# A change to a kernel

A Trainium2 kernel in raw Bass. Each change is traced through the code before it is run; then its result is given, and at the end why.

## The inputs

From the reference program:

~~~python
D_MODEL = 1024
BATCH = 1
SEQ = 1024
DEPTH = 1
DEC_BATCH = 1
DEC_SEQ = 64
PAST_LEN = 512
CHUNK = 64
HEAD_DIM = 64
A_HEADS = 8
A_KV = 2
IDX_HEADS = 4
IDX_DIM = 64
TOPK_MAX = 256
Q_BLOCK = 128
B_HEADS = 8
B_KV = 2
WINDOW = 128
W_CHUNKS = WINDOW // CHUNK
A_WIDTH = A_HEADS * HEAD_DIM
B_WIDTH = B_HEADS * HEAD_DIM
N_BUCKETS = 32
MAX_DISTANCE = 1024
EPS = 1e-6
NEG = -1e30
COL_NAMES = ('a_q', 'a_k', 'a_v', 'a_z', 'i_q', 'i_k', 'i_w', 'b_q', 'b_k', 'b_v', 'b_z', 'g_a', 'g_b')
COL_SIZES = (A_WIDTH, A_KV * HEAD_DIM, A_KV * HEAD_DIM, A_WIDTH, IDX_HEADS * IDX_DIM, IDX_DIM, IDX_HEADS,
             B_WIDTH, B_KV * HEAD_DIM, B_KV * HEAD_DIM, B_WIDTH, D_MODEL, D_MODEL)
IN_WIDTH = sum(COL_SIZES)
kernel_name = 'hybrid_dsa_swa_stream_step'
_drawn_inputs = setup_inputs
def setup_inputs(seed: int = 0) -> dict:
    key = jax.random.key(seed)
    ks = jax.random.split(key, 22)
    f32 = jnp.float32
    def nrm(k, shape, s=1.0):
        return s * jax.random.normal(k, shape, f32)
    wc = min(WINDOW, PAST_LEN)
    return {
        'x_prompt': nrm(ks[0], (BATCH, SEQ, D_MODEL)),
        'x_sample': nrm(ks[1], (DEC_BATCH, DEC_SEQ, D_MODEL)),
        'cache_a_k': nrm(ks[2], (DEPTH, DEC_BATCH, PAST_LEN, A_KV, HEAD_DIM)),
        'cache_a_v': nrm(ks[3], (DEPTH, DEC_BATCH, PAST_LEN, A_KV, HEAD_DIM)),
        'cache_a_ik': nrm(ks[4], (DEPTH, DEC_BATCH, PAST_LEN, IDX_DIM)),
        'cache_b_k': nrm(ks[5], (DEPTH, DEC_BATCH, wc, B_KV, HEAD_DIM)),
        'cache_b_v': nrm(ks[6], (DEPTH, DEC_BATCH, wc, B_KV, HEAD_DIM)),
        'c_prompt': nrm(ks[7], (BATCH, D_MODEL)),
        'c_sample': nrm(ks[8], (DEC_BATCH, D_MODEL)),
        'norm_g': 1.0 + nrm(ks[9], (DEPTH, D_MODEL), 0.05),
        'w_ada': nrm(ks[10], (DEPTH, D_MODEL, 3 * D_MODEL), 0.5 * D_MODEL ** -0.5),
        'b_ada': nrm(ks[11], (DEPTH, 3 * D_MODEL), 0.01),
        'w_in': nrm(ks[12], (DEPTH, D_MODEL, IN_WIDTH), D_MODEL ** -0.5),
        'a_q_norm': 1.0 + nrm(ks[13], (DEPTH, HEAD_DIM), 0.05),
        'a_k_norm': 1.0 + nrm(ks[14], (DEPTH, HEAD_DIM), 0.05),
        'b_q_norm': 1.0 + nrm(ks[15], (DEPTH, HEAD_DIM), 0.05),
        'b_k_norm': 1.0 + nrm(ks[16], (DEPTH, HEAD_DIM), 0.05),
        'b_sinks': nrm(ks[17], (DEPTH, B_HEADS)),
        'rel_bias': nrm(ks[18], (N_BUCKETS, A_HEADS + B_HEADS), 0.5),
        'w_oa': nrm(ks[19], (DEPTH, A_WIDTH, D_MODEL), A_WIDTH ** -0.5),
        'w_ob': nrm(ks[20], (DEPTH, B_WIDTH, D_MODEL), B_WIDTH ** -0.5),
        'w_out': nrm(ks[21], (DEPTH, D_MODEL, D_MODEL), D_MODEL ** -0.5),
    }
def setup_inputs(seed=0):
    import zlib
    import numpy as np
    out = dict(_drawn_inputs(seed))
    spreads = {}
    factors = {'cache_a_k': 5.068,
     'cache_a_v': 3.998,
     'cache_a_ik': 4.492,
     'b_ada': 4.099,
     'a_q_norm': 8.0,
     'b_q_norm': 43.38,
     'b_sinks': 64.0,
     'rel_bias': 6.302}
    for name, (base, spread) in spreads.items():
        noise = np.random.default_rng([zlib.crc32(name.encode()), seed]).standard_normal(out[name].shape)
        drawn = base * np.exp(spread * noise) if base else spread * noise
        out[name] = jnp.asarray(drawn.astype(out[name].dtype))
    for name, factor in factors.items():
        out[name] = (out[name] * factor).astype(out[name].dtype)
    return out
~~~

## The kernel

This version passes the check below. Parts that the changes do not touch are left out, as marked.

~~~python
import concourse.bass as bass
from concourse import mybir
from contextlib import ExitStack
F32 = mybir.dt.float32
F32R = mybir.dt.float32r
BF16 = mybir.dt.bfloat16
I32 = mybir.dt.int32
ALU = mybir.AluOpType
ACT = mybir.ActivationFunctionType
AX = mybir.AxisListType
D = 1024
KD = D // 128
SEQ, DEC, PAST, WIN = 1024, 64, 512, 128
TOK = SEQ + DEC
NT = SEQ // 128 + 1
SAMPLE = NT - 1
# ... lines 17 to 25 left out
BIAS_L = 1151
# ... lines 27 to 34 left out
def build_program(nc, t):
    ctx = ExitStack()
    with ctx:
        def at(name, shape, dt, offset):
            return nc.alloc_sbuf_tensor_at(name, shape, dt, offset=SBUF0 + offset)
        def sem(name):
            return ctx.enter_context(nc.semaphore(name))
# ... lines 42 to 44 left out
        HH = at("HH", [128, KD, TOK], F32R, 0)
        HL = at("HL", [128, KD, TOK], F32R, 34816)
        WB = 69632
# ... lines 48 to 50 left out
        XB = WB + 65536 + 8192
        XT = at("XT", [128, KD, TOK], F32, XB)
        IQT = at("IQT", [128, 4, TOK], F32R, XB)
        IKT = at("IKT", [128, 2, SEQ], F32R, XB + 17408)
        IKTS = at("IKTS", [128, 2, PAST + DEC], F32R, XB + 25600)
        STG2 = at("STG2", [128, 2, CW], F32, XB + 30208)
        STG = at("STG", [128, 3, CW], F32, XB)
        ZS = at("ZS", [128, 2, 384], F32, XB + 6144)
        ZC = at("ZC", [128, 2, 384], F32, XB + 9216)
        TD = at("TD", [DEC, 2, 4, 128], F32, XB + 6144)
        TD1 = at("TD1", [128, KD, CW], F32, WB + 16384)
        HS = at("HS", [128, KD, 128], F32R, XB + 20352)
        MASK = at("MASK", [128, 5184], BF16, XB + 24448)
        SCB = XB + 34816
# ... lines 65 to 68 left out
        WADA = [[at(f"WADA{f}_{k}", [128, D], F32, 34816 * (k // 4) + 17408 * f + 4096 * (k % 4)) for k in range(KD)]
# ... lines 70 to 76 left out
        WGATE = [at(f"WGATE{i}", [128, D], F32, XB + 12288 + 4096 * i) for i in range(2)]
        GSB = at("GSB", [128, D // 4], F32, XB + 20480)
        off = [SM]
        def small(name, shape, dt=F32):
# ... lines 81 to 109 left out
        NM = small("NM", [128, 2, 8])
        DEN = small("DEN", [128, 2, 8])
# ... lines 112 to 120 left out
        RYQ = at("RYQ", [128, NT * 20], F32, XB + 23552)
        assert SBUF0 + off[0] + 9792 + 720 <= 229344, off[0]
        BTA = at("BTA", [128, 8, TOK], F32, 0)
        BTB = at("BTB", [128, 8, TOK], F32, 34816)[:, :, 384:640]
# ... lines 125 to 129 left out
        BTAP = at("BTAP", [128, 4, PAST + DEC], F32, 23552)
        BTBP = at("BTBP", [128, 4, WIN + DEC], F32, 121856)
        IDP = at("IDP", [128, 2, DEC], BF16, XB + 22528)
        RAWB = at("RAWB", [128, 8, 264], F32, 108544)
        RAWB0 = at("RAWB0", [128, 8, TOK], F32, 34816)[:, :, 896:1028]
        NSINKP = at("NSINKP", [128, 4], F32, XB + 22816)
        CORNER = at("CORNER", [128, 8, CHUNK], F32, XB + 18432)
        P0 = at("P0", [128, 8, 132], F32, SCB)
        BT0 = at("BT0", [128, 8, 128], F32, SCB + 4224)
        PT0 = [at(f"PTS{i}", [128, 256], F32, SCB + 8320 + 1024 * i) for i in range(3)]
        BB0 = at("BB0", [128, 8, 128], F32, SCB + 11392)
        VA0 = at("VA0", [128, 128], F32, SCB + 16384)
        VB0 = at("VB0", [128, 128], F32, SCB + 17920)
        KTBS = at("KTBS", [128, 2, WIN + DEC], F32R, 116992)
        VA = at("VA", [128, 8, TOK], F32, 34816)[:, :, 640:768]
        VAS = at("VAS", [128, 5, 128], F32, 124928)
        VB = at("VB", [128, 8, TOK], F32, 34816)[:, :, 768:896]
        VBS = at("VBS", [128, 2, 128], F32, 132608)
# ... lines 148 to 153 stand in the diff
        RDT = at("RDT", [8, 2, 128], F32, SCB + 16896)
        PT = [at("PT0", [128, 1024], F32, SCB + 8192), at("PT1", [128, 1024], F32, SCB + 12288),
              at("PT2", [128, 1024], F32, XB + 18432)]
        ATS = at("ATS", [128, 2, 4, 128], F32, off[0])
        CK = at("CK", [128, 5, 128], F32, off[0] + 8192)
        ZH = at("ZH", [128, KD, TOK], F32R, 0)
        ZL = at("ZL", [128, KD, TOK], F32R, 34816)
        MH = at("MH", [128, KD, TOK], F32R, 69632)
        ML = at("ML", [128, KD, TOK], F32R, 104448)
        ZST = [at(f"ZST{g}", [128, KD, GROUPS[g][1]], F32, (WB, WB + 12288, 98304)[g]) for g in range(3)]
        WOH = [at("WOH0", [128, KD, 128], F32R, 135168), at("WOH1", [128, KD, 128], F32R, XB)]
        WOL = [at("WOL0", [128, KD, 128], F32R, 139264), at("WOL1", [128, KD, 128], F32R, XB + 4096)]
        ORAW = at("ORAW", [128, 2, KD, 128], F32, XB + 8192)
        GT = at("GT", [128, 3, 2, 384], F32, XB + 16384)
        TM = at("TM", [128, 2, 3, 384], F32, XB + 25600)
# ... lines 169 to 177 left out
        URAW = [at(f"URAW{i}", [128, KD, YW], F32, XB + 8192 * i) for i in range(2)]
# ... lines 179 to 186 left out
        YDEC = [YITEMS.index((c, SAMPLE)) for c in range(NYC)]
        snat = nc.dram_tensor("snat", [TOK, NAT_W], F32).ap()
        gz = nc.dram_tensor("gz", [3 * D, TOK], F32).ap()
        rdd = nc.dram_tensor("rdd", [2 * NT, 8, 128], F32).ap()
        attd = nc.dram_tensor("attd", [D, TOK], F32).ap()
        btad = nc.dram_tensor("btad", [128, 8, 1024], F32).ap()
        btbd = nc.dram_tensor("btbd", [128, 8, 256], F32).ap()
# ... lines 194 to 202 left out
        wada_in = [[sem(f"wada_in{f}_{k}") for k in range(KD)] for f in range(2)]
# ... lines 204 to 243 left out
        mask_done = sem("mask_done")
        piece_pe = sem("piece_pe")
        piece_ev = sem("piece_ev")
        nat_copied = sem("nat_copied")
        z_pool = sem("z_pool")
        stg2_out = [sem(f"stg2_out{i}") for i in range(2)]
        stg_out = [sem(f"stg_out{i}") for i in range(3)]
        corner_set = sem("corner_set")
        corner_out = sem("corner_out")
        kva_in = sem("kva_in")
        kvb_in = sem("kvb_in")
        kvc_in = sem("kvc_in")
# ... lines 256 to 261 stand in the diff
        rms_ready = sem("rms_ready")
        xg_ready = sem("xg_ready")
        xn4_ready = sem("xn4_ready")
        split_hi = sem("split_hi")
        k_out = [sem(f"k_out{i}") for i in range(2)]
        copy_out = sem("copy_out")
        qk_pe = sem("qk_pe")
        min_done = sem("min_done")
        exp_done = sem("exp_done")
        tr_pe = sem("tr_pe")
        tev_dve = sem("tev_dve")
        tev_act = sem("tev_act")
        pv_pe = sem("pv_pe")
# ... lines 275 to 282 left out
        az_hi = sem("az_hi")
# ... lines 284 to 303 left out
        for tt in range(2, NT):
            SOFF[tt] = o
            o += keys_of(tt)
        MOFF = {}
        o = 0
        for tt in range(NT):
            MOFF[tt] = o
            o += keys_of(tt)
        PARTS = [(0, 128), (128, 512), (512, TOK)]
# ... lines 313 to 318 left out
        CHUNKS = [("idx", 0, IDX_W)]
# ... lines 320 to 323 left out
        PIECES = []
# ... lines 325 to 331 left out
        NP = len(PIECES)
        NF = NP - 4
        PEND = [len([1 for c, _, _ in PIECES if c <= e]) for e in range(NCH)]
        ZP = [p for p, (c, j, w) in enumerate(PIECES) if w[0] == "z"]
        GATE_AT = {ZP[j]: j for j in range(GK)}
        NAT0 = 4
        STG_Q = [p - NT for p in range(NP)]
# ... lines 339 to 354 left out
        HEADS = [4 * (i % 2) + i // 2 for i in range(8)]
        SPAIRS = [0, 2, 1, 3]
        UNITS = [(tt, br, h) for tt in range(NT) for br in range(2) for h in (SPAIRS if tt == SAMPLE else HEADS)]
        NU = len(UNITS)
        U8 = 16 * SAMPLE
        GEND = [max(u for u, x in enumerate(UNITS) if x[:2] == (g // 2, g % 2)) + 1 for g in range(2 * NT)]
# ... lines 361 to 364 left out
        def unit_keys(u):
            tt, br, _ = UNITS[u]
            return keys_b(tt) if br else keys_of(tt)
        def paired(u):
            return unit_keys(u) <= 256
        PSLOT = []
        for u in range(NU):
            PSLOT.append(PSLOT[-1] if paired(u) and u % 2 else len(set(PSLOT)))
        def obank(i, b):
            return bank(1 - i % 2 + 2 * b)
        def scores_of(u):
            b = 2 * (u % 2)
            if u >= NU - 4:
                return bank(b)
            if u < 16:
                return bank(2 + u % 2)
            if unit_keys(u) > 512:
                return PS[:, b:b + 2, :].rearrange("p b n -> p (b n)")
            return bank(b + u // 2 % 2)
        def scores_free(u):
            if u in (16, 18):
# ... lines 386 to 394 stand in the diff
            j, g = OPROJ[i]
            return j >= 4 and g == 0
        def p_col(u, b):
            return 128 * (b + (u % 2) * ((unit_keys(u) + 127) // 128) * paired(u))
        def slot_free(u):
            return 8 if PSLOT[u] == 9 else (max([v for v in range(u) if PSLOT[v] == PSLOT[u] - 3]) // 2 + 1) if PSLOT[u] >= 3 else 0
        RGX = (2 * SAMPLE - 1, 2 * SAMPLE, 2 * SAMPLE + 1)
        def ats(g):
            return ATX[:] if g == 2 * SAMPLE + 1 else ATS[:, g % 2, :, 0:rows_of(g // 2)]
        S0, S1 = -23, NU + 9
        TP = {s: [] for s in range(S0, S1)}
        for s in range(S0, S1):
            if 0 <= s - 3 < NU and not paired(s - 3):
                for j in range((unit_keys(s - 3) + 511) // 512):
                    TP[s].append(("P", s - 3, j))
            if 0 <= s - 4 < NU and paired(s - 4) and s % 2 == 0:
                TP[s].append(("P", s - 4, 0))
        for tt in range(NT):
            for n, x in enumerate((("K", tt, 0), ("Q", tt, 0), ("Q", tt, 1))):
                TP[16 * (tt - 1) + 9 + 2 * n if tt >= 2 else 5 + 2 * n if tt else n - 14].append(x)
        for i in range(5):
            TP[16 * (2 + i) + 6].append(("C", i, 0))
        for g in range(2 * NT):
            TP[GEND[g] + (4 if g in RGX else 3)].append(("R", g, 0))
        TQ = [(s, x) for s in range(S0, S1) for x in TP[s]]
        TIDX = {x: q for q, (_, x) in enumerate(TQ)}
# ... lines 421 to 430 left out
        ZT_AT = {U8 + 2 + g % 2 if g // 2 == SAMPLE else GEND[g] - 4: g for g in range(2 * NT)}
        def prep(s, after):
            return PREP0.get(s - after)
        def k_stores(tt):
            return tt // 2 + 1 + (tt >= SAMPLE - 1)
# ... lines 436 to 438 left out
        for q, (_, x) in enumerate(TQ):
            if split(x):
                EV.append("L")
            elif x[0] == "P" and unit_keys(x[1]) > 512:
                EV.append("SV"[x[2]])
            elif x[0] == "R" and x[1] in RGX:
                EV.append("V")
            else:
                EV.append("V" if EV.count("V") <= EV.count("S") else "S")
# ... lines 448 to 457 left out
        def split_parts(x):
            q = TIDX[x]
# ... lines 460 to 464 left out
            if x[0] == "Q":
                dst = (QTP if tt == SAMPLE else QT[tt % 2])[:, :, 4 * x[2]:4 * x[2] + 4, :]
                return [(dst[:, 0, :, :], dst[:, 1, :, :], src[:, :, 0:r])]
            if tt == SAMPLE:
                return [(dst[:, 0, c:c + r], dst[:, 1, c:c + r], src[:, br, 0:r])
                        for br, (dst, c) in enumerate(((KTAS, PAST), (KTBS, WIN)))]
            return [(KT[:, :, 0, tcols(tt)], KT[:, :, 1, tcols(tt)], src[:, 0:2, :])]
        def split_high(act, x):
            act.wait_ge(tr_pe, TIDX[x] + 1)
            if x == ("Q", 1, 0):
                act.wait_ge(lo_done, KD * NCH)
            if x[0] == "Q" and x[1] >= 2:
                act.wait_ge(qk_pe, 16 * (x[1] - 1))
            for high, _, src in split_parts(x):
                last = nc.scalar.copy(high, src)
            last.then_inc(split_hi, 1)
        def split_low(dve, x):
            dve.wait_ge(split_hi, EV[:TIDX[x] + 1].count("L"))
# ... lines 483 to 485 left out
        def last_t(u):
            return TIDX[("P", u - u % 2 * paired(u), (unit_keys(u) + 511) // 512 - 1)]
        def t_evac(eng, copy, x, done):
            q = TIDX[x]
            eng.wait_ge(tr_pe, q + 1)
            src = bank(4 + q % 3).rearrange("p (b n) -> p b n", b=4)
            if x[0] == "P":
                u, j = x[1], x[2]
                r, nk = 128, unit_keys(u) - 512 * j
                full, part = min(4, nk // 128), nk % 128 if nk < 512 else 0
                dst = pslot(u)[:, 512 * j:min(512 * (j + 1), 256 if u < 16 else 1024)].rearrange("p (b n) -> p b n", n=128)
                if slot_free(u):
                    eng.wait_ge(pv_pe, slot_free(u))
# ... lines 499 to 510 left out
            elif x[0] == "R" and x[1] in RGX:
# ... lines 512 to 515 left out
                if g // 2 == SAMPLE:
                    eng.wait_ge(qk_pe, U8)
# ... lines 518 to 525 left out
        def rsqrt_chain(link, out, ss, v, i, tmp, scale):
            link(nc.vector.tensor_scalar(v, ss, scale, EPS, ALU.mult, ALU.add))
            link(nc.vector.tensor_scalar(i, v.bitcast(I32), 1, None, ALU.arith_shift_right))
            link(nc.vector.tensor_scalar(i, i, -1.0, float(0x5F3759DF), ALU.mult, ALU.add))
            for step in range(3):
# ... lines 531 to 533 left out
                link(nc.vector.tensor_scalar(tmp, tmp, -0.5, 1.5, ALU.mult, ALU.add))
                link(nc.vector.tensor_tensor(out, y, tmp, ALU.mult))
        def token_scale(eng, k, a, b):
            for m0, m1, j in ((a, min(b, SEQ), 0), (SEQ, b, 1)):
                if m0 < m1:
                    x = XT[:, k, m0:m1]
                    if eng is nc.vector:
                        last = nc.vector.tensor_scalar(x, x, SCL[:, k, j:j + 1], MOD[:, k, j:j + 1], ALU.mult, ALU.add)
                    else:
                        last = nc.scalar.activation(x, x, ACT.Identity, scale=SCL[:, k, j:j + 1], bias=MOD[:, k, j:j + 1])
# ... lines 544 to 548 left out
        def _(sp):
            def raw_load(n):
# ... lines 551 to 555 left out
                _, c0, cw = CHUNKS[c]
# ... lines 557 to 616 left out
            def g_store(p):
                _, _, w = PIECES[p]
# ... lines 619 to 622 left out
            for p, (c, j, w) in enumerate(PIECES):
# ... lines 624 to 628 left out
                elif w[0] == "z":
                    sp.wait_ge(z_pool, ZP.index(p) + 1)
# ... lines 631 to 649 left out
                if c == NCH - 1 and j == 0:
                    sp.wait_ge(piece_pe, PEND[NCH - 2])
# ... lines 652 to 656 left out
                    for dst, src in ((t["pa_v"], snat[0:SEQ, 640:768]), (t["sa_v"], snat[SEQ:TOK, 640:768]),
                                     (t["pb_v"], snat[SEQ - WIN:SEQ, 1408:1536]),
                                     (t["sb_v"][0:WIN - DEC, :], t["cache_bv"][DEC:WIN, :]),
                                     (t["sb_v"][WIN - DEC:WIN, :], snat[SEQ:TOK, 1408:1536]),
# ... lines 661 to 678 left out
                if c == NCH - 1 and j == 6:
                    sp.wait_ge(xn4_ready, 1)
                    sp.dma_start(t["pa_k"][tcols(0), :], XX[0][:, 8:10, :]).then_inc(k_out[0], 16)
            sp.wait_ge(piece_pe, NF)
            vp = snat[0:SEQ, :].rearrange("(n p) c -> p n c", p=128)
            sp.dma_start(BTA[:, :, 768:1024], btad[:, :, 768:1024]).then_inc(kvc_in, 16)
# ... lines 685 to 701 left out
            for s in range(S0, S1):
                if s in (5, 9, 13, 17):
                    g_store(NF + s // 4 - 1)
                if s == 17:
                    sp.wait_ge(piece_pe, NP)
                    for dst, src in ((CK[:, 0:4, :], t["cache_ak"].rearrange("(n p) c -> p n c", p=128)), (CK[:, 4, :], t["cache_bk"]),
                                     (VAS[:, 0:4, :], t["cache_av"].rearrange("(n p) c -> p n c", p=128)),
                                     (VAS[0:DEC, 4, :], snat[SEQ:TOK, 640:768]),
                                     (VBS[:, 0, :], t["cache_bv"]), (VBS[0:DEC, 1, :], snat[SEQ:TOK, 1408:1536])):
                        sp.dma_start(dst, src).then_inc(rest_in, 16)
                if s == NU + 1:
                    sp.wait_ge(exp_done, NU)
                    g_load(0)
                if s in BT_AT:
                    tt = BT_AT[s]
                    if tt >= 3:
                        sp.wait_ge(min_done, 16 * (tt - 1) + 1)
                    sp.dma_start(BTA[:, :, 896 - 128 * tt:1024 - 128 * tt], btad[:, :, 896 - 128 * tt:1024 - 128 * tt]).then_inc(bta_in, 16)
# ... lines 720 to 723 left out
                if s in ZT_AT:
                    g = ZT_AT[s]
                    r = rows_of(g // 2)
                    if g == 2 * SAMPLE + 1:
                        sp.wait_ge(pv_pe, 8)
# ... lines 729 to 731 left out
                if s == U8 - 2:
                    sp.wait_ge(tr_pe, TIDX[("Q", SAMPLE, 1)] + 1)
                    sp.wait_ge(xn4_ready, NT)
                    sp.wait_ge(k_out[0], 16 * k_stores(SAMPLE - SAMPLE % 2))
                    sp.wait_ge(k_out[1], 16 * k_stores(SAMPLE - 1 + SAMPLE % 2))
                    sp.dma_start(ORAW[:, 0, :, :], wo_v[:, :, 0:128]).then_inc(oraw_in[0], 16)
                    sp.wait_ge(qk_pe, U8)
# ... lines 739 to 742 left out
                if s in RB_AT:
                    g = RB_AT[s]
                    n = nh(g // 2)
                    wait_evac(sp, TIDX[("R", g, 0)])
                    sp.dma_start(rdd[g, 0:n, :], RDT[0:n, g % 2, :]).then_inc(rdd_out[g % 2], 16)
                if s - 1 in RB_AT:
# ... lines 749 to 751 left out
                    if g == 0:
                        sp.wait_ge(piece_pe, NP)
# ... lines 754 to 759 left out
                if tt is not None:
                    r = rows_of(tt)
                    if tt >= 1:
                        sp.wait_ge(xn4_ready, tt + 1)
                        dst = t["sa_k"] if tt == SAMPLE else t["pa_k"][tcols(tt), :]
                        sp.dma_start(dst, XX[tt % 2][0:r, 8:10, :]).then_inc(k_out[tt % 2], 16)
                    if tt == SAMPLE:
                        sp.dma_start(t["sb_k"][WIN - DEC:WIN, :], XX[tt % 2][0:r, 18:20, :]).then_inc(k_out[tt % 2], 16)
                    if tt == SAMPLE - 1:
                        sp.dma_start(t["pb_k"], XX[tt % 2][0:r, 18:20, :]).then_inc(k_out[tt % 2], 16)
                if s in OUT_AT:
                    g = OUT_AT[s]
                    tt, br = g // 2, g % 2
                    if g in RGX:
                        wait_evac(sp, TIDX[("R", g, 0)])
                    else:
                        sp.wait_ge(zr_done, g + 1)
                    sp.dma_start(attd[512 * br:512 * (br + 1), tcols(tt)].rearrange("(b p) n -> p b n", p=128),
                                 ATS[:, g % 2, :, 0:rows_of(tt)]).then_inc(att_out[g % 2], 16)
                    if g == 2 * SAMPLE - 1:
                        sp.wait_ge(qk_pe, U8)
# ... lines 781 to 783 left out
            sp.wait_ge(pv_pe, NU // 2)
# ... lines 785 to 820 left out
            for i, (c, tt) in enumerate(YITEMS):
# ... lines 822 to 832 left out
            sp.wait_ge(k_out[0], 16 * k_stores(SAMPLE - SAMPLE % 2))
            sp.wait_ge(k_out[1], 16 * k_stores(SAMPLE - 1 + SAMPLE % 2))
# ... lines 835 to 839 left out
        def _(pool):
# ... lines 841 to 854 left out
            def pack_rows(c):
                dst = packed_rows(c)
                nc.gpsimd.tensor_copy(dst[:, :, 0:DEC], HH[:, :, SEQ:TOK].bitcast(F32))
                nc.gpsimd.tensor_copy(dst[:, :, DEC:2 * DEC], HL[:, :, SEQ:TOK].bitcast(F32)).then_inc(hs_ready, 1)
            def add_halves(c, p):
                dst = STG2[0:DEC, p % 2, :] if c == 1 else STG[0:DEC, STG_Q[p] % 3, :]
                pool.wait_ge(piece_ev, p + 1)
                nc.gpsimd.tensor_tensor(dst.rearrange("p (a n) -> p a n", a=4), half_sum(c, 0), half_sum(c, 1), ALU.add).then_inc(nat_copied, 1)
            for i in range(ITEMS):
# ... lines 864 to 868 left out
                if i == NT:
                    pool.wait_ge(score_pe, SHEADS.index((SAMPLE - 1, 3)) + 1)
# ... lines 871 to 888 left out
            for p, (c, j, w) in enumerate(PIECES):
# ... lines 890 to 893 left out
                if w[0] == "z":
                    z = ZP.index(p)
# ... lines 896 to 903 left out
            def wo_low(j):
                pool.wait_ge(ow_hi, j + 1)
                nc.gpsimd.tensor_tensor(WOL[j % 2][:], ORAW[:, j % 2, :, :], WOH[j % 2][:].bitcast(F32), ALU.subtract).then_inc(ow_lo, 1)
# ... lines 907 to 909 left out
            for s in range(S0, S1):
                tt = prep(s, NORM_AT)
                if tt is not None:
                    r = rows_of(tt)
                    x = XX[tt % 2][0:r, :, :]
                    pool.wait_ge(qkv_in, 16 * (tt + 1))
                    if tt >= 2:
                        pool.wait_ge(k_out[tt % 2], 16 * k_stores(tt - 2))
                        pool.wait_ge(tr_pe, TIDX[("Q", tt - 2, 1)] + 1)
                    for g, (c0, h0) in enumerate(((0, 0), (512, 8), (768, 10), (1280, 18))):
                        if g % 2:
                            last = nc.gpsimd.tensor_tensor(x[:, h0:h0 + 2, :], QKV[0:r, c0:c0 + 128].rearrange("p (h d) -> p h d", h=2),
                                                           GAM[0:r, g:g + 1, :].broadcast_to([r, 2, HD]), ALU.mult)
                        else:
                            nc.gpsimd.tensor_tensor(x[:, h0:h0 + 8, :].rearrange("p (j k) d -> p k j d", k=2),
                                                    QKV[0:r, c0:c0 + 512].rearrange("p (k j d) -> p k j d", k=2, j=4),
                                                    GAM[0:r, g:g + 1, :].unsqueeze(1).broadcast_to([r, 2, 4, HD]), ALU.mult)
# ... lines 927 to 934 stand in the diff
                    pool.wait_ge(att_done, g + 1)
# ... lines 936 to 942 stand in the diff
                pool.wait_ge(m_hi, i + 1)
                nc.gpsimd.tensor_tensor(ML[:, MLP[j], g0:g0 + gn], TM[:, i % 2, 2, 0:gn], MH[:, j, g0:g0 + gn].bitcast(F32), ALU.subtract).then_inc(m_lo, 1)
                if g == 2 and j + 2 < KD:
                    pool.wait_ge(ow_hi, j + 3)
                    nc.gpsimd.tensor_tensor(WOL[j % 2][:], ORAW[:, j % 2, :, :], WOH[j % 2][:].bitcast(F32), ALU.subtract).then_inc(ow_lo, 1)
                if g == 1 and 2 <= j < 6:
                    q = j - 2
                    pool.wait_ge(u_hi, 2 * (q + 1))
                    nc.gpsimd.tensor_tensor(UL[0][:, 2 * q:2 * q + 2, :], UQ[q % 2][:], UH[0][:, 2 * q:2 * q + 2, :].bitcast(F32), ALU.subtract).then_inc(u_lo, 2)
            u_low(pool, 1)
            for i, (c, tt) in enumerate(YITEMS):
                if tt == 4 and c + 2 < NYC:
                    u_low(pool, c + 2)
# ... lines 956 to 960 left out
                nc.gpsimd.tensor_tensor(YO[0:r, i % 3, :], YT[0:r, i % 3, :], XR[0:r, i % 3, :], ALU.add).then_inc(y_add, 1)
        @block.scalar
        def _(act):
            def w_hi(n):
# ... lines 965 to 974 left out
                if k == 0 and c >= 3:
                    act.wait_ge(piece_pe, PEND[c - 2])
# ... lines 977 to 980 left out
            for n, tt in enumerate(SQ_ACT):
# ... lines 982 to 998 left out
            for q, (f, part) in enumerate(HORDER):
# ... lines 1000 to 1020 left out
            def relus(tt):
                for h in range(4):
                    n = SHEADS.index((tt, h))
                    r, nk = rows_of(tt), keys_of(tt)
                    act.wait_ge(score_pe, n + 1)
                    v = PS[0:r, 4 + 2 * (n % 2):6 + 2 * (n % 2), :].rearrange("p b n -> p (b n)")[:, 0:nk]
                    nc.scalar.activation(v, v, ACT.Relu, scale=HD ** -0.5 * 0.5).then_inc(relu_done, 1)
            def nat_evac(c, j, p):
# ... lines 1029 to 1039 left out
                blocks = [b for b in range(8) if (8 * (c - 1) + b) % 12 < 10]
                for b in blocks:
# ... lines 1042 to 1048 left out
            for i in range(ITEMS + 1):
                if 0 <= i - 1 - NAT0 < NT:
                    act.wait_ge(piece_pe, i - NAT0)
# ... lines 1052 to 1080 left out
            def bias_table(j):
                if j < 4:
                    cols, dst, first = slice(256 * j, 256 * j + 256), btad, 127 + 256 * j
                else:
                    cols, dst, first = slice(0, 256), btbd, 8 * BIAS_L + 895
                act.wait_ge(bvd_out, 16)
                nc.scalar.dma_start(dst[:, :, cols].rearrange("p h j -> h p j"),
                                    bass.AP(bvd.tensor, first, [[BIAS_L, 8], [-1, 128], [1, 256]])).then_inc(bias_out, 16)
            for p, (c, j, w) in enumerate(PIECES):
# ... lines 1090 to 1092 left out
                act.wait_ge(piece_pe, p + 1)
# ... lines 1094 to 1097 left out
                else:
# ... lines 1099 to 1101 left out
                    else:
                        z = ZP.index(p)
# ... lines 1104 to 1114 left out
                for n in EARLY_AT.get(p, ()):
                    split_high(act, TQ[n][1])
            def attention_high(q):
                g, half = AZ[q]
                g0, gn = GROUPS[g]
                act.wait_ge(z_in[g], 16)
                if g == 2:
                    for x in RGX[1:]:
                        wait_evac(act, TIDX[("R", x, 0)])
                ks = slice(4 * half, 4 * half + 4)
                nc.scalar.activation(ZH[:, ks, g0:g0 + gn], ZST[g][:, ks, :], ACT.Copy).then_inc(az_hi, 1)
            for s in range(S0, S1):
                if s == U8 - 6:
                    act.wait_ge(xg_ready, NT)
                    act.wait_ge(qk_pe, U8 - 8)
# ... lines 1130 to 1132 left out
                if s == U8 - 7:
                    act.wait_ge(min_done, U8 - 8)
# ... lines 1135 to 1137 left out
                if s == U8 - 4:
                    act.wait_ge(pv_pe, (U8 - 8) // 2)
# ... lines 1140 to 1145 left out
                if s in (4, 8, 12, 16):
                    p = NF + s // 4 - 1
                    q, gn = STG_Q[p], GROUPS[0][1]
                    act.wait_ge(piece_pe, p + 1)
                    act.wait_ge(stg_out[q % 3], 16 * (q // 3))
                    nc.scalar.activation(STG[:, q % 3, 0:gn], bank(pbank(p))[:, 0:gn], ACT.Copy).then_inc(piece_ev, 1)
                for x in TP[s]:
                    if split(x) and TIDX[x] >= EARLY_T:
                        split_high(act, x)
                    elif EV[TIDX[x]] == "S":
                        t_evac(act, nc.scalar.copy, x, tev_act)
                if 0 <= s < NU:
                    u = s
                    tt, br, h = UNITS[u]
# ... lines 1160 to 1165 stand in the diff
                        if tt == SAMPLE:
                            src = RAWB[:, h, 256 - nk:257]
                    nc.scalar.activation(out, src, ACT.Exp, scale=-1.0,
                                         bias=NM[0:r, br, h:h + 1], accum_out=DEN[0:r, br, h:h + 1]).then_inc(exp_done, 1)
# ... lines 1170 to 1189 stand in the diff
                act.wait_ge(m_dve, i + 1)
                nc.scalar.activation(MH[:, j, g0:g0 + gn], TM[:, i % 2, 2, 0:gn], ACT.Copy).then_inc(m_hi, 1)
                if i + 1 < 3 * KD and late(i + 1):
                    gate = GT[:, (i + 3) % 3, 1, 0:GROUPS[0][1]]
                    act.wait_ge(g_in[(i + 1) % 3], 32 * ((i + 1) // 3 + 1))
                    nc.scalar.activation(gate, gate, ACT.Sigmoid).then_inc(g_sig, 1)
                if i == 1:
                    for q in range(4, 6):
                        attention_high(q)
                if g == 2 and j + 2 < KD:
                    act.wait_ge(oraw_in[j % 2], 16 * (j // 2 + 2))
                    act.wait_ge(o_pe, i + 1)
                    nc.scalar.activation(WOH[j % 2][:], ORAW[:, j % 2, :, :], ACT.Copy).then_inc(ow_hi, 1)
# ... lines 1203 to 1218 left out
            nc.scalar.activation(MS[:, :, 0:DEC], MH[:, :, SEQ:TOK].bitcast(F32), ACT.Copy)
            for k0, k1 in ((0, 5), (5, 7), (7, 8)):
                last = nc.scalar.activation(MS[:, k0:k1, DEC:2 * DEC], ML[:, MLP[k0]:MLP[k0] + k1 - k0, SEQ:TOK].bitcast(F32), ACT.Copy)
# ... lines 1222 to 1230 left out
        def _(dve):
# ... lines 1232 to 1243 left out
            for a, b in ((0, 4), (4, NT)):
                for tt in range(a, b):
# ... lines 1246 to 1249 left out
                    link(V.tensor_tensor_reduce(out=SQJ[0:r, :], in0=XNAT[tt][0:r, :], in1=XNAT[tt][0:r, :], scale=1.0,
                                                scalar=0.0, op0=ALU.mult, op1=ALU.add, accum_out=SS[0:r, tt:tt + 1]))
# ... lines 1252 to 1266 left out
            def modulation(f):
# ... lines 1268 to 1272 left out
                for kind in range(2):
                    mk = slice(8 * kind + 4 * f, 8 * kind + 4 * f + 4)
                    last = V.tensor_tensor(MOD[:, mk, :].rearrange("p (c b) j -> p c b j", c=2), rows[:, 2 * kind:2 * kind + 2, :, 0:2],
                                           BADA[:, mk].rearrange("p (c b) -> p c b", c=2).unsqueeze(3).broadcast_to([128, 2, 2, 2]), ALU.add)
                last.then_inc(mod_ready, 1)
                dve.wait_ge(mod_ready, f + 1)
                V.scalar_tensor_tensor(out=SCL[:, ks, :], in0=MOD[:, 8 + 4 * f:12 + 4 * f, :], scalar=1.0,
                                       in1=NG[:, ks].unsqueeze(2).broadcast_to([128, 4, 2]), op0=ALU.add, op1=ALU.mult).then_inc(scl_ready, 1)
# ... lines 1281 to 1296 left out
            for q, (f, part) in enumerate(HORDER):
# ... lines 1298 to 1308 left out
            def scores(tt):
                r, nk = rows_of(tt), keys_of(tt)
                out = SC[0:r, SOFF[tt]:SOFF[tt] + nk]
                for h in range(4):
                    n = SHEADS.index((tt, h))
                    v = PS[0:r, 4 + 2 * (n % 2):6 + 2 * (n % 2), :].rearrange("p b n -> p (b n)")[:, 0:nk]
# ... lines 1315 to 1317 left out
                    else:
                        dve.wait_ge(acc_done, n)
                        last = V.scalar_tensor_tensor(out=out, in0=v, scalar=IW[0:r, tt, h:h + 1], in1=out, op0=ALU.mult, op1=ALU.add)
                    last.then_inc(acc_done, 1)
                if tt != SAMPLE:
                    dve.wait_ge(acc_done, SHEADS.index((tt, 3)) + 1)
                    link(V.memset(SC[0:CHUNK, SOFF[tt] + nk - CHUNK:SOFF[tt] + nk], -NEG_BIG))
            def pick_rounds(tiles, rounds, unroll, last=True):
                n = len(tiles)
                with dve.Fori(0, rounds // unroll):
                    for un in range(unroll):
                        for a, tt in enumerate(tiles):
# ... lines 1330 to 1333 left out
                        for a, tt in enumerate(tiles):
# ... lines 1335 to 1342 left out
            def mask(tt):
                r, nk = rows_of(tt), keys_of(tt)
                V.tensor_scalar(MASK[0:r, MOFF[tt]:MOFF[tt] + nk], SC[0:r, SOFF[tt]:SOFF[tt] + nk],
# ... lines 1346 to 1351 left out
            dve.wait_ge(acc_done, SHEADS.index((SAMPLE - 1, 3)) + 1)
# ... lines 1353 to 1355 left out
            for tt in range(2):
                nk = keys_of(tt)
                link(V.memset(MASK[:, MOFF[tt]:MOFF[tt] + nk], 0.0))
                V.memset(MASK[0:CHUNK, MOFF[tt] + nk - CHUNK:MOFF[tt] + nk], NEG_BIG).then_inc(mask_done, 1)
            for i in range(2):
                dve.wait_ge(stg2_out[i], 16 * ((NT + 1 - i) // 2))
            link(V.memset(MASK[DEC:128, MOFF[SAMPLE]:MOFF[SAMPLE] + PAST + DEC], 0.0))
# ... lines 1363 to 1382 left out
            for s in range(S0, S1):
                if s == 0:
# ... lines 1385 to 1387 left out
                    dve.wait_ge(piece_pe, NF)
# ... lines 1389 to 1394 left out
                if s == 22:
                    dve.wait_ge(piece_pe, NP)
# ... lines 1397 to 1401 left out
                if s % 16 == 0 and 32 <= s < U8:
                    dve.wait_ge(bta_in, 16 * (s // 16 - 1))
                if s == U8:
                    dve.wait_ge(btp_in[0], 32)
                if s == GEND[2 * SAMPLE]:
                    dve.wait_ge(btp_in[1], 32)
                    dve.wait_ge(exp_done, U8)
                    V.tensor_copy(RAWB[:, 0:4, 256], NSINKP[:])
                if s in FIN_AT:
                    g = FIN_AT[s]
                    r = rows_of(g // 2)
                    dve.wait_ge(pv_pe, GEND[g] // 2)
# ... lines 1414 to 1416 left out
                if 0 <= s < NU:
                    u = s
                    tt, br, h = UNITS[u]
                    r, nk = 128, unit_keys(u)
                    if br == 0:
                        j0 = 896 - 128 * tt
                        bias = BTAP[:, h, :] if tt == SAMPLE else BTA[:, h, j0:j0 + nk] if tt else BT0[:, h, :]
                        init = 3.0e38
                    else:
                        bias = BTBP[:, h, :] if tt == SAMPLE else BTB[:, h, :] if tt else BB0[:, h, :]
                        init = (NSINKP if tt == SAMPLE else NSINK)[:, h:h + 1]
                    dve.wait_ge(qk_pe, u + 1)
                    if br:
                        dve.wait_ge(exp_done, max(u - 8, 1))
                    elif pbuf_free(u):
# ... lines 1432 to 1437 stand in the diff
                    if split(x):
                        split_low(dve, x)
                    elif EV[TIDX[x]] == "V":
                        t_evac(dve, V.tensor_copy, x, tev_dve)
                if s in RD_AT:
                    g = RD_AT[s]
                    tt, br = g // 2, g % 2
                    n = nh(tt)
                    dve.wait_ge(exp_done, GEND[g])
                    if g in RGX:
                        dve.wait_ge(tr_pe, TIDX[("R", g - 1, 0)] + 1)
                        link(V.reciprocal(RDEN[:, br, 0:n], DEN[:, br, 0:n]))
                        V.tensor_copy(RDX[:, 0:n // 2, :].rearrange("p b (k d) -> p b k d", k=2),
                                      RDEN[:, br, 0:n].rearrange("p (k b) -> p b k", k=2).unsqueeze(3).broadcast_to([128, n // 2, 2, HD])).then_inc(rden_done, 1)
                    else:
                        if g >= 2:
                            dve.wait_ge(tr_pe, TIDX[("R", g - 2, 0)] + 1)
                        V.reciprocal(RDEN[:, br, 0:n], DEN[:, br, 0:n]).then_inc(rden_done, 1)
# ... lines 1456 to 1462 stand in the diff
            attention_low(3)
            for i in range(3 * KD):
                j, g = OPROJ[i]
                gn = GROUPS[g][1]
                dve.wait_ge(o_pe, i + 1)
                dve.wait_ge(g_in[i % 3], 32 * (i // 3 + 1))
                if i >= 2:
                    dve.wait_ge(m_lo, i - 1)
                if late(i):
                    dve.wait_ge(g_sig, len([n for n in range(i + 1) if late(n)]))
                V.tensor_tensor(TM[:, i % 2, 0, 0:gn], obank(i, 0)[:, 0:gn], GT[:, (i + 2) % 3, 0, 0:gn], ALU.mult)
                link(V.tensor_tensor(TM[:, i % 2, 1, 0:gn], obank(i, 1)[:, 0:gn], GT[:, (i + 2) % 3, 1, 0:gn], ALU.mult))
                V.tensor_tensor(TM[:, i % 2, 2, 0:gn], TM[:, i % 2, 0, 0:gn], TM[:, i % 2, 1, 0:gn], ALU.add).then_inc(m_dve, 1)
# ... lines 1476 to 1479 left out
            for i, (c, tt) in enumerate(YITEMS):
# ... lines 1481 to 1484 left out
                if tt == SAMPLE:
                    dve.wait_ge(y_up, c + 1)
                    link(V.tensor_tensor(YS[:, c % 2, :], bank(4 + i % 3)[0:r, 0:YW], YS[:, c % 2, :], ALU.add))
# ... lines 1488 to 1492 left out
        def _(pe):
            T = nc.tensor
            def three(out, wh, wl, mh, ml, first, last):
                T.matmul(out, wh, mh, start=first, stop=False)
# ... lines 1497 to 1566 left out
            def score_head(tt, h):
                r, nk = rows_of(tt), keys_of(tt)
                keys = IKTS if tt == SAMPLE else IKT
                n = SHEADS.index((tt, h))
                if n >= 2:
                    pe.wait_ge(acc_done, n - 1)
                for b in range(0, nk, 512):
                    m = min(512, nk - b)
# ... lines 1575 to 1578 left out
            def piece(p, quarters=range(4)):
# ... lines 1580 to 1606 left out
                if quarters[-1] == 3:
                    last.then_inc(piece_pe, 1)
# ... lines 1609 to 1646 left out
            def transposes(x):
                q = TIDX[x]
# ... lines 1649 to 1653 left out
                if x[0] == "P":
                    u = x[1]
                    tt = UNITS[u][0]
                    r, nk = 128, unit_keys(u)
                    pe.wait_ge(exp_done, u + 1 + paired(u))
                    for v in (u, u + 1)[0:1 + paired(u)]:
                        for b in range(4 * x[2], min(4 * x[2] + 4, (nk + 127) // 128)):
                            m, c = min(128, nk - 128 * b), p_col(v, b) % 512
# ... lines 1662 to 1673 left out
                else:
                    r = rows_of(x[1])
                    pe.wait_ge(xn4_ready, x[1] + 1)
                    first = [10 * x[2] + 2 * b for b in range(4)] if x[0] == "Q" else [8, 18]
                    for b, h0 in enumerate(first):
                        last = T.transpose(out[:, 128 * b:128 * b + r],
                                           XX[x[1] % 2][0:r, h0:h0 + 2, :].rearrange("p a d -> p (a d)"), IDF[0:r, 0:r])
                last.then_inc(tr_pe, 1)
            for p in range(NT + 1, NF):
# ... lines 1683 to 1685 left out
                for n in EARLY_AT.get(p, ()):
                    transposes(TQ[n][1])
            def score_pair(first):
                tt, br, h = UNITS[first]
                nk = unit_keys(first)
                if h == 0:
                    wait_evacs(pe, TIDX[("Q", tt, br)])
                if scores_free(first) > 0:
                    pe.wait_ge(min_done, scores_free(first))
                if br == 0:
                    keys, k0 = (KTAS if tt == SAMPLE else KT[:, 0]), 0
                else:
                    keys, k0 = (KTBS, 0) if tt == SAMPLE else (KT[:, 1], 128 * max(tt - 1, 0))
                last = {}
                for b in range(0, nk, 512):
                    m = min(512, nk - b)
                    for n, (pq, pk) in enumerate(((0, 0), (1, 0), (0, 1))):
                        for u in (first, first + 1):
                            half = slice(HD * (u % 2), HD * (u % 2) + HD)
                            if tt == SAMPLE:
                                q = QTP[half, pq, 4 * br + 2 * h:4 * br + 2 * h + 2, :].rearrange("p a n -> p (a n)")
# ... lines 1707 to 1715 stand in the diff
                            last[u] = T.matmul(scores_of(u)[:, b:b + m], ident, MASK[:, MOFF[tt] + b:MOFF[tt] + b + m], start=False, stop=True)
                    last[u].then_inc(qk_pe, 1)
            def alone(u):
                return u < 16 or u == NU - 2 or max(unit_keys(u), unit_keys(u - 2)) > 512
            def oproj(i, quarters):
                j, g = OPROJ[i]
                g0, gn = GROUPS[g]
                for q in quarters:
                    b = q // 2
                    if q % 2 == 0 and j == 0:
                        pe.wait_ge(az_lo, AZ.index((g, b)) + 1)
                    for k in range(2 * q, 2 * q + 2):
# ... lines 1728 to 1732 left out
            for s in range(S0, S1):
                if s == NU:
                    pe.wait_ge(ow_lo, 1)
                    pe.wait_ge(min_done, NU - 4)
                if NU <= s < NU + 4:
                    oproj(0, (s - NU,))
# ... lines 1739 to 1744 left out
                if s in (15, 17):
                    pe.wait_ge(piece_ev, NP - (s == 15))
# ... lines 1747 to 1752 left out
                if 0 <= s < NU and s % 2 == 0 and alone(s):
                    score_pair(s)
                if 0 <= s + 1 < NU and s % 2 and not alone(s + 1):
                    score_pair(s + 1)
                for x in TP[s]:
                    if TIDX[x] >= EARLY_T:
                        transposes(x)
                if 0 <= s - 4 < NU and s % 2 == 1:
                    u = s - 5
                    tt, br, h = UNITS[u]
                    r, nk = 128, unit_keys(u)
                    wait_evacs(pe, last_t(u + 1))
                    g = 2 * tt + br
                    if h == 0 and g >= 1:
                        pe.wait_ge(att_done, g)
                    kb = (nk + 127) // 128
                    for b in range(kb):
                        m = min(128, nk - 128 * b)
                        for kv in range(2):
                            half = slice(HD * kv, HD * (kv + 1))
                            if br == 0:
# ... lines 1774 to 1778 left out
                    last.then_inc(pv_pe, 1)
            for i in range(1, 3 * KD):
# ... lines 1781 to 1783 left out
                if i == 1:
                    pe.wait_ge(min_done, NU)
# ... lines 1786 to 1788 left out
            for i, (c, tt) in enumerate(YITEMS):
# ... lines 1790 to 1851 left out
    for name, shape in zip(_OUT_NAMES, _OUT_SHAPES):
# ... lines 1853 to 1856 left out
~~~

## The check

Each version is built for the chip and then run in the instruction-level simulator with its race detector on. The run must end, and the outputs must be finite and agree with the reference within bounds. A version can fail by a data race, a semaphore race, a deadlock, NaN or inf, wrong values, a read of memory that it has not written, or a refusal by the build. The simulator fills memory that was never written with NaN and refuses most reads of bytes that still belong to an earlier tile.

## Change 1, to the kernel above

~~~diff
--- before.py
+++ after.py
@@ -148,6 +148,8 @@
         XX = [at("XX0", [128, 20, HD], F32, XB + 8192), at("XX1", [128, 20, HD], F32, XB + 13312)]
         PB = [at(f"PB{i}", [128, 1024], F32, o) for i, o in enumerate((off[0] + 4096, XB, XB + 4096, SCB + 4096, SCB))]
         NPB = len(PB)
+        PBX = at("PBX", [128, 2, 256], F32, XB + 16384)
+        MB = at("MB", [128, 8, TOK], F32, 34816)
         RB = at("RB", [128, 4, 128], F32, 118784)
         ATX = at("ATX", [128, 4, DEC], F32, SCB + 17920)
         RDX = at("RDX", [128, 8, TOK], F32, 34816)[:, 0:4, 896:1024]
@@ -256,6 +258,7 @@
         g_sig = sem("g_sig")
         rest_in = sem("rest_in")
         bta_in = sem("bta_in")
+        mb_ready = sem("mb_ready")
         btp_in = [sem(f"btp_in{i}") for i in range(2)]
         zt_in = [sem(f"zt_in{i}") for i in range(2)]
         qkv_in = sem("qkv_in")
@@ -386,9 +389,18 @@
                 return 15 + (u == 18)
             return u if u < 16 or u >= NU - 2 or max(unit_keys(u), unit_keys(u - 2)) > 512 else u - 2
         def pbuf(u):
-            return P0[:, u % 8, :] if u < 16 else PB[(u - 16) % NPB][:]
+            return P0[:, u % 8, :] if u < 16 else PBX[:, u % 2, :] if u in (NU - 4, NU - 3) else PB[(u - 16) % NPB][:]
         def pbuf_free(u):
             return last_t(u - (8 if u < 16 else NPB)) + 1 if u >= (21 if u >= 16 else 8) else last_t(14) + 1 if u >= 19 else 0
+        MB_UNITS = [u for u, x in enumerate(UNITS) if 3 <= x[0] < SAMPLE and x[1] == 0]
+        MB_AT = {}
+        for n, u in enumerate(MB_UNITS):
+            MB_AT.setdefault(u - 8 if n % 8 < 3 else u - 2, []).append(u)
+        def masked_bias(u):
+            c = 128 * (MB_UNITS.index(u) % 3)
+            return MB[:, 0:unit_keys(u) // 128, c:c + 128]
+        def blocks(x):
+            return x.rearrange("p (a n) -> p a n", n=128)
         def pslot(u):
             return (PT0 if u < 16 else PT)[PSLOT[u] % 3]
         def late(i):
@@ -927,8 +939,23 @@
                     last.then_inc(xg_ready, 1)
                     pool.wait_ge(xg_ready, tt + 1)
                     nc.gpsimd.tensor_tensor(x, x, RYQ[0:r, 20 * tt:20 * tt + 20].unsqueeze(2).broadcast_to([r, 20, HD]), ALU.mult).then_inc(xn4_ready, 1)
+                for u in MB_AT.get(s, ()):
+                    n = MB_UNITS.index(u)
+                    tt, _, h = UNITS[u]
+                    nk = unit_keys(u)
+                    j0 = 896 - 128 * tt
+                    if n == 0:
+                        pool.wait_ge(piece_pe, NP)
+                    if n % 8 == 0:
+                        pool.wait_ge(bta_in, 16 * (tt - 1))
+                    if n >= 3:
+                        pool.wait_ge(min_done, MB_UNITS[n - 3] + 1)
+                    nc.gpsimd.tensor_tensor(masked_bias(u), blocks(BTA[:, h, j0:j0 + nk]), blocks(MASK[:, MOFF[tt]:MOFF[tt] + nk]),
+                                            ALU.add).then_inc(mb_ready, 1)
                 if s == NU - 1:
                     wo_low(0)
+                    pool.wait_ge(tr_pe, last_t(NU - 8) + 1)
+                    wo_low(1)
                 if s in ZR_AT:
                     g = ZR_AT[s]
                     r = rows_of(g // 2)
@@ -936,7 +963,6 @@
                     pool.wait_ge(rb_in, 32 * (g + 1))
                     z = ATS[:, g % 2, :, 0:r]
                     nc.gpsimd.tensor_tensor(z, z, RB[:, :, 0:r], ALU.mult).then_inc(zr_done, 1)
-            wo_low(1)
             for i in range(3 * KD):
                 j, g = OPROJ[i]
                 g0, gn = GROUPS[g]
@@ -1160,6 +1186,9 @@
                     r, nk = 128, unit_keys(u)
                     act.wait_ge(min_done, u + 1)
                     out = src = pbuf(u)[:, 0:nk + br]
+                    if u == NU - 4:
+                        act.wait_ge(k_out[1], 16 * k_stores(SAMPLE - 1))
+                        act.wait_ge(tr_pe, TIDX[("Q", SAMPLE - 1, 1)] + 1)
                     if br:
                         act.wait_ge(tr_pe, pbuf_free(u))
                         src = RAWB[:, h, 0:257] if tt else RAWB0[:, h, 0:129]
@@ -1170,20 +1199,20 @@
                 if s == U8:
                     act.wait_ge(min_done, U8 - 8)
                     attention_high(0)
-                if s == U8 + 4:
+                if s == U8 + 3:
                     attention_high(1)
                 if s == U8 + 5:
                     act.wait_ge(oraw_in[0], 16)
                     act.wait_ge(qk_pe, U8)
                     nc.scalar.activation(WOH[0][:], ORAW[:, 0, :, :], ACT.Copy).then_inc(ow_hi, 1)
-                if s == NU + 3:
-                    act.wait_ge(tr_pe, last_t(NU - 3) + 1)
+                if s == U8 + 6:
                     act.wait_ge(oraw_in[1], 16)
                     nc.scalar.activation(WOH[1][:], ORAW[:, 1, :, :], ACT.Copy).then_inc(ow_hi, 1)
+                if s == NU:
                     act.wait_ge(min_done, NU)
                     attention_high(2)
-            act.wait_ge(pv_pe, NU // 2)
-            attention_high(3)
+                if s == NU + 2:
+                    attention_high(3)
             for i in range(3 * KD):
                 j, g = OPROJ[i]
                 g0, gn = GROUPS[g]
@@ -1432,6 +1461,9 @@
                         dve.wait_ge(tr_pe, pbuf_free(u))
                     out = (RAWB[:, h, 256 - nk:256] if tt else RAWB0[:, h, 0:128]) if br else pbuf(u)[:, 0:nk]
                     v = scores_of(u)[:, 0:nk]
+                    if u in MB_UNITS:
+                        dve.wait_ge(mb_ready, MB_UNITS.index(u) + 1)
+                        out, v, bias = blocks(out), blocks(v), masked_bias(u)
                     V.tensor_tensor_reduce(out=out, in0=v, in1=bias, scale=1.0, scalar=init,
                                            op0=ALU.add, op1=ALU.min, accum_out=NM[0:r, br, h:h + 1]).then_inc(min_done, 1)
                 for x in TP[s]:
@@ -1456,7 +1488,7 @@
                 if s == U8 + 2:
                     dve.wait_ge(qk_pe, U8 - 8)
                     attention_low(0)
-                if s == U8 + 6:
+                if s == U8 + 5:
                     attention_low(1)
             attention_low(2)
             dve.wait_ge(zr_done, 2 * SAMPLE - 1)
@@ -1707,9 +1739,9 @@
                             else:
                                 q = QT[tt % 2][half, pq, 4 * br + h, :]
                             last[u] = T.matmul(scores_of(u)[:, b:b + m], q, keys[half, pk, k0 + b:k0 + b + m],
-                                               start=(n == 0), stop=(n == 2 and (br == 1 or tt < 2)))
+                                               start=(n == 0), stop=(n == 2 and (br == 1 or tt < 2 or first in MB_UNITS)))
                 for u in (first, first + 1):
-                    if br == 0 and tt >= 2:
+                    if br == 0 and tt >= 2 and u not in MB_UNITS:
                         ident = IDP[:].rearrange("p a n -> p (a n)") if tt == SAMPLE else IDB[:]
                         for b in range(0, nk, 512):
                             m = min(512, nk - b)
~~~

### Trace

1. Hunks in order.
- New `PBX` (XB+16384, 2048 bytes) and `MB` (34816, [128, 8, TOK] F32).
- New semaphore `mb_ready`.
- `pbuf` sends units NU-4 and NU-3 to `PBX`. `MB_UNITS`, `MB_AT`, `masked_bias` and `blocks` are added.
- Pool adds bias and mask into `MB`, and `wo_low(1)` moves to s = NU-1 with a `tr_pe` wait.
- ACT gets two waits at NU-4. `attention_high(1)` moves to U8+3, the `WOH[1]` copy to U8+6, `attention_high(2)` to NU and `attention_high(3)` to NU+2. Two waits go: `last_t(NU - 3)` and `pv_pe` NU//2.
- DVE waits on `mb_ready` and uses 3-D views. `attention_low(1)` moves to U8+5.
- PE drops the mask matmul for `MB_UNITS` and stops at n == 2.

2. Numbers. SAMPLE = 8, so U8 = 128 and NU = 136. `MB_UNITS` is 48..55, 64..71, 80..87, 96..103, 112..119: 40 units. Tile 3 has nk = 512 (4 blocks), tile 7 has 1024 (8 blocks), so `MB[:, 0:nk//128, ...]` fits its 8 rows. The slot columns are 0, 128 and 256, ending at 384.

3. Does `MB` overlap live data? Its bytes are 34816 + 4352k + 0..1535. `BTB` has columns 384:640, `VA` 640:768, `VB` 768:896, `RAWB0` and `RDX` 896 and up. What remains in the printed lines is `WADA` and then `HL` before, and `ZL` after. `HL` is read by the projection pieces, and n == 0 has `pool.wait_ge(piece_pe, NP)`. `ZL` is written from DVE step 130, after ACT's `attention_high(0)` behind `min_done` 120; the last `MB` read is unit 119, which is min_done 120. Unprinted buffer lines cannot be checked here.

4. Slot reuse. n = 0, 1, 2 run at s = 40, 41, 42. n = 3 (u = 51) at s = 49 waits min_done 49, unit 48 read. n = 8 (u = 64) at s = 56 waits MB_UNITS[5]+1 = 54, and slot 8%3 = 2 was last used by n = 5. n = 39 (u = 119) at s = 117 waits MB_UNITS[36]+1 = 117, unit 116. The wait is on the completed reader each time. DVE unit 48 waits mb_ready 1 and unit 119 waits 40; only Pool increments it, in the same order.

5. Inputs of the Pool add. `BTA` columns for tile 3 are 512:1024. Pool waits bta_in 32 at n = 0. That DMA was issued only after SP's `min_done` 33, and unit 32 reads columns 640:1024, so its own loads were seen by DVE (the `kvc_in` wait itself is not printed). The masks are written by DVE before its step loop, so the same chain covers them. The operands are SBUF on Pool, F32 with BF16 converted on read; no PSUM is touched.

6. Can bta_in 32 be met by another DMA's increments? Tile 4's DMA waits min_done 49, which needs mb_ready 1, which needs Pool past its wait. The last case: tile 7 waits 96, and no later tile is loaded on it in the printed lines. No ambiguity arises.

7. Does anything overwrite `BTA` early now that Pool reads it? Every min_done of unit u implies mb_ready for u, so the Pool read has finished. `ZH` writes wait min_done 120. Waits that protected DVE's reads protect Pool's too.

8. Deadlock by Pool order? At s = 56 Pool waits tile 4's DMA, which wants min_done 49, needing only n = 0, already issued at 40. n = 3..7 are issued at u-2. A `ZR` for g = 2tt-1 needs PV at PE step 16tt+3, whose scores need minima around unit 16tt+3; MB for that unit is issued at Pool step 16tt+1. For this to block, `ZR_AT` or `NORM_AT` would have to sit earlier than their inputs; both tables are left out. R transposes stand at GEND+3, so a ZR step after that is the consistent reading, and the early issue of three units per tile leaves slack.

9. Values. The mask used to be added through `IDB`; now it is added directly. The min and `scale=-1.0` drop large positives, so adding MASK positively matches an identity of one (the IDB contents are not printed). The fp32 order differs trivially. `start` at n == 0 and `stop` at n == 2 leave a complete group per bank. `blocks` splits contiguous columns of scores and P, with block order equal to key order, and all three views are [128, nk/128, 128]. Only one input is PSUM. The inner `blocks` list in `nat_evac` is local to that function.

10. `PBX`. Units 132 and 133 have 192 keys, so 193 columns fit 256. The bytes XB+16384..18432 are the tail of `XX1` (XB+13312..18432), and `ORAW` ends at XB+16384. XX1's last tile is 7: k_stores(7) = 3+1+1 = 5 stores, matching tiles 1, 3, 5, 7 and `pb_k`; ACT waits 80 and the Q(7,1) transpose before unit 132. `PT2` starts at XB+18432. `GT` overlaps: slot 0 is XB+16384, but i = 0 uses slot (0+2)%3 = 2 at XB+22528, and `g_load(0)` is the only printed load in the loop. Slot 0 also covers PT2, whose readers end with PV, and SP waits `pv_pe` NU//2 after the loop.

11. `WOH[1]` at XB, written at ACT s = 134. PB[1] was last held by (127-16)%5 = 1, unit 127. Unit 132's wait `pbuf_free` = last_t(127)+1 comes earlier on ACT. `WOL[1]` at XB+4096: PB[2] last holder is 128, and Pool waits last_t(NU-8)+1, exactly that. `wo_low(1)` needs ow_hi 2, which ACT gives at 134 without needing Pool.

12. `attention_high(1)` at s = 131. If it covers rows 4..7, columns 0:384, row 6 is 26112..27648, inside `BTAP` (23552..32768), read by units 128..131. The block stands after that step's exp, which waited min_done 132. So it closes exactly one step earlier than before. `attention_low(1)` at DVE 133 needs az_hi 2 from ACT step 131, which asks only min_done 132.

13. The removed ACT `pv_pe` NU//2. `attention_high(3)` writes rows of the BTA region; min_done NU is waited at s = 136, and PV reads PT, VAS and VBS, elsewhere. Does MH or ML lose protection? PE signals oproj(0) possibly before the last PV at s = 139, and VBS lies under ML. DVE, however, waits pv_pe GEND[17]/2 = 68 in `FIN_AT` before its tail, and m_dve follows that, then m_hi, then ML. The order holds.

14. `attention_high(2)` at 136 may block on z_in[1], whose issue line is left out. ACT's remaining `t_evac` work is at most P(134) at s = 138; tokens 384:768 do not depend on it by printed lines.

15. Weighing: the riskiest new access is Pool's write of MB over HL and beside live columns; `piece_pe` NP and the min_done n-3 wait close it. Residual doubt is Pool queue order against `ZR_AT` and the unseen z_in[1] load, either a deadlock. The forecast is a pass.

Verdict before the run: it passes the check (chance of passing: 83 in 100).

### Result

The version passed the check. It also gave the right result on a Trainium2 chip.

## Why change 1 passed

A near version failed with a data race:

~~~text
RaceCondition: Single-core race (core 0)
READ(BTAP_146) without proper synchronization with prior op WRITE(ZH_184) which is Activation instruction #763, but this READ is only synchronized with Activation instructions through #760.
Prior Instruction I-3491 : ACT Activation wait:S[z_in0]>=16 out=[dt.float32r@ZH_184_set+4352:[[8704, 128], [1088, 4], [1, 384]]] in=[dt.float32@ZST0_188_set+1536:[[3072, 128], [1, 1536]], 0, 1, 0] func=ActivationFunctionType.Copy  update:S[az_hi]++1
[cut]
~~~

From that version to this one:

~~~diff
--- before.py
+++ after.py
@@ -1200,5 +1200,5 @@
                     act.wait_ge(min_done, U8 - 8)
                     attention_high(0)
-                if s == U8 + 2:
+                if s == U8 + 3:
                     attention_high(1)
                 if s == U8 + 5:
@@ -1489,5 +1489,5 @@
                     dve.wait_ge(qk_pe, U8 - 8)
                     attention_low(0)
-                if s == U8 + 4:
+                if s == U8 + 5:
                     attention_low(1)
             attention_low(2)
~~~

The tightest spot is `attention_high(1)`. By the message it writes `ZH` rows 4 to 7, 384 columns each. A row is 4352 bytes, so row 6 covers bytes 26112 to 27648 and row 7 covers 30464 to 32000. `BTAP` starts at 23552 with 2304 bytes per head: head 1 is 25856 to 28160, head 3 is 30464 to 32768.

`SPAIRS = [0, 2, 1, 3]` makes unit 130 the reader of head 1 and unit 131 the reader of head 3. ACT's only printed guard is `act.wait_ge(min_done, u + 1)` before the exp of the same step. With `if s == U8 + 3:` ACT has passed min_done 132, so DVE has finished unit 131.

The near version had `if s == U8 + 2:`. There min_done 131 covers unit 130 but not 131, so row 7 could be written while head 3 was still wanted. The message names this write, I-3491, against a READ of `BTAP`. The reader is likely unit 131's `tensor_tensor_reduce`; the message does not print it. Its `wait:S[z_in0]>=16` orders nothing against DVE.

The deciding rule, an overwrite by another engine must be ordered after the last reader (here by that reader's semaphore), comes from the code's offsets and waits, and the message confirms it.

The trace in hindsight. The forecast was right. Step 12 decided it: it placed the block after the exp that had waited min_done 132. Step 12 is incomplete, though: it worked out only row 6, which meets head 1 and is already safe at min_done 131. Row 7 over head 3, unit 131, is what forces min_done 132.

The weighing in step 15 named `MB` as the riskiest access and left out this margin of one step. Step 8 rested on the left-out `ZR_AT` and `NORM_AT`, step 13 on `FIN_AT`, step 14 on the unseen z_in[1] load, and step 9 on the unprinted `IDB` contents. The pass settles the two deadlock doubts for this program.

To carry over. When a write into aliased memory is moved earlier on another engine, list every row it covers against every head read there, in the order of the units, and check that the semaphore count passed at the new step includes the last of those readers.
